# A change to a kernel

A Trainium2 kernel in raw Bass. Each change is traced through the code before it is run; then its result is given, and at the end why.

## The inputs

From the reference program:

~~~python
D_MODEL = 1024
BATCH = 1
SEQ = 256
DEPTH = 2
GRID_W = 64
CTX_LEN = 256
CONV_CH = 256
CONV_WIDTH = 31
NAT_HEADS = 4
NAT_HEAD_DIM = 64
NAT_W = NAT_HEADS * NAT_HEAD_DIM
NAT_KH = 8
NAT_KW = 16
FNET_GROUPS = 4
FNET_GROUP_DIM = 64
FNET_W = FNET_GROUPS * FNET_GROUP_DIM
GQA_Q_HEADS = 8
GQA_KV_HEADS = 2
GQA_HEAD_DIM = 64
GQA_Q_W = GQA_Q_HEADS * GQA_HEAD_DIM
GQA_KV_W = GQA_KV_HEADS * GQA_HEAD_DIM
GQA_WINDOW = 128
GQA_BLOCK = 128
ROPE_BASE = 10000.0
PEER_HEADS = 8
PEER_N_KEYS = 128
PEER_N_EXPERTS = PEER_N_KEYS * PEER_N_KEYS
PEER_TOPK = 16
PEER_D_KEY = 256
PEER_CHUNK = 128
N_BRANCH = 4
LN_EPS = 1e-5
NEG_INF = -1e30
DEEPNORM_ALPHA = (2 * DEPTH) ** 0.25
DEEPNORM_BETA = (8 * DEPTH) ** -0.25
IN_SIZES = (2 * CONV_CH, NAT_W, NAT_W, NAT_W, FNET_W, GQA_Q_W, GQA_KV_W, GQA_KV_W, N_BRANCH * D_MODEL)
IN_TOTAL = sum(IN_SIZES)
kernel_name = "hybrid_parallel_branch_peer_diffusion_block"
_drawn_inputs = setup_inputs
def setup_inputs(seed: int = 0) -> dict:
    key = jax.random.key(seed)
    ks = jax.random.split(key, 28)
    f32 = jnp.float32
    D = D_MODEL
    L = DEPTH
    def nrm(k, shape, s):
        return jax.random.normal(k, shape, f32) * s
    return {
        "x": nrm(ks[0], (BATCH, SEQ, D), 1.0),
        "c": nrm(ks[1], (BATCH, D), 1.0),
        "ctx": nrm(ks[2], (BATCH, CTX_LEN, D), 1.0),
        "c_ctx": nrm(ks[3], (D,), 1.0),
        "w_ada": nrm(ks[4], (L, D, 6 * D), D ** -0.5),
        "b_ada": nrm(ks[5], (L, 6 * D), 0.01),
        "w_in": nrm(ks[6], (L, D, IN_TOTAL), D ** -0.5),
        "b_in": nrm(ks[7], (L, IN_TOTAL), 0.01),
        "conv_w": nrm(ks[8], (L, CONV_WIDTH, CONV_CH), CONV_WIDTH ** -0.5),
        "conv_b": nrm(ks[9], (L, CONV_CH), 0.01),
        "conv_ln_g": 1.0 + nrm(ks[10], (L, CONV_CH), 0.1),
        "conv_ln_b": nrm(ks[11], (L, CONV_CH), 0.01),
        "nat_rpb": nrm(ks[12], (L, NAT_HEADS, 2 * NAT_KH - 1, 2 * NAT_KW - 1), 0.1),
        "gqa_sink": nrm(ks[13], (L, GQA_Q_HEADS), 1.0),
        "w_branch_a": nrm(ks[14], (L, CONV_CH, D), CONV_CH ** -0.5),
        "w_branch_b": nrm(ks[15], (L, NAT_W, D), NAT_W ** -0.5),
        "w_branch_c": nrm(ks[16], (L, FNET_W, D), FNET_W ** -0.5),
        "w_branch_d": nrm(ks[17], (L, GQA_Q_W, D), GQA_Q_W ** -0.5),
        "w_out": nrm(ks[18], (L, D, D), D ** -0.5 * DEEPNORM_BETA),
        "ln1_g": 1.0 + nrm(ks[19], (L, D), 0.1),
        "ln1_b": nrm(ks[20], (L, D), 0.01),
        "peer_wq": nrm(ks[21], (L, D, PEER_HEADS * PEER_D_KEY), D ** -0.5),
        "peer_k1": nrm(ks[22], (L, PEER_HEADS, PEER_N_KEYS, PEER_D_KEY // 2), (PEER_D_KEY // 2) ** -0.5),
        "peer_k2": nrm(ks[23], (L, PEER_HEADS, PEER_N_KEYS, PEER_D_KEY // 2), (PEER_D_KEY // 2) ** -0.5),
        "peer_u": nrm(ks[24], (L, PEER_N_EXPERTS, D), D ** -0.5),
        "peer_v": nrm(ks[25], (L, PEER_N_EXPERTS, D), DEEPNORM_BETA),
        "ln2_g": 1.0 + nrm(ks[26], (L, D), 0.1),
        "ln2_b": nrm(ks[27], (L, D), 0.01),
    }
def setup_inputs(seed=0):
    import zlib
    import numpy as np
    out = dict(_drawn_inputs(seed))
    spreads = {}
    factors = {'b_in': 4.754,
     'conv_b': 16.24,
     'conv_ln_b': 22.208,
     'nat_rpb': 5.342,
     'gqa_sink': 8.0,
     'ln2_b': 2.857}
    for name, (base, spread) in spreads.items():
        noise = np.random.default_rng([zlib.crc32(name.encode()), seed]).standard_normal(out[name].shape)
        drawn = base * np.exp(spread * noise) if base else spread * noise
        out[name] = __import__('jax').numpy.asarray(drawn.astype(out[name].dtype))
    for name, factor in factors.items():
        out[name] = (out[name] * factor).astype(out[name].dtype)
    return out
~~~

## The kernel

This version passes the check below. Parts that the changes do not touch are left out, as marked.

~~~python
import concourse.bass as bass
from concourse import mybir
from contextlib import ExitStack
F32 = mybir.dt.float32
BF16 = mybir.dt.bfloat16
U32 = mybir.dt.uint32
ALU = mybir.AluOpType
ACT = mybir.ActivationFunctionType
AX = mybir.AxisListType.X
D = 1024
P = 128
TOK = 256
TT = TOK // P
KD = D // P
DEPTH = 2
GRID_W = 64
ROWS = TOK // GRID_W
TAPS = 31
DH = 64
# ... lines 20 to 23 left out
KEPT = 3
HEADS, TOPK, NKEY = 8, 16, 128
SEG = 2 * HEADS
# ... lines 27 to 33 left out
R_ADA, R_CB, R_CG, R_CLB, R_GQ, R_CW, R_L1, R_L2, R_END = 50, 98, 100, 102, 104, 108, 170, 186, 202
GRP = 4
SLOTS = 10
QUERY_SLOTS = 8
ZW = 63
NG = TOK // GRP
NR = NG // TT
NW = 3
LEAD = 8
TILE = 2 * D
GATE_A = TILE + 4 * P
GATE_B = TILE + 6 * P
SLOT = GATE_B
WAVE = TT * 2 * TOK + 2 * P + P + 2 * TOK
ADA = 8
ROW_TILES = [(0, i) for i in range(ADA, 24)] + [(1, i) for i in range(24)]
ROW_SLOTS = 6
LAT0, CTX0, LAT1 = 0, 1, 2
class Front:
    def __init__(self, layer, stream, units, own, tiles=tuple(range(TT)), weights=None):
        self.l, self.s, self.units, self.own, self.tiles, self.weights = layer, stream, units, own, tiles, weights
        self.t0, self.nt = tiles[0], len(tiles)
        self.cols = slice(self.t0 * P, (self.t0 + self.nt) * P)
class Back:
    def __init__(self, layer, stream, f, front, early, apart):
        self.l, self.s, self.f, self.front, self.early, self.apart = layer, stream, f, front, early, apart
UNITS_CV = [("T", 0, 0, ("cv", 0)), ("T", 0, 1, ("cv", 1)), ("T", 1, 0, ("cv", 2)), ("T", 1, 1, ("cv", 3))]
UNITS_Q = [("T", 2, 0, ("nq", 0)), ("T", 2, 1, ("nq", 1))]
UNITS_K = [("T", 3, 0, ("nk", 0)), ("T", 3, 1, ("nk", 1))]
UNITS_V = [("N", 4, 0, 0), ("N", 4, 0, 1)]
UNITS_F = [("N", 5, 1, 0), ("N", 5, 1, 1)]
UNITS_GQ = [("Q", 6, 0, ("gq", 0)), ("Q", 6, 1, ("gq", 1)), ("Q", 7, 0, ("gq", 2)), ("Q", 7, 1, ("gq", 3))]
UNITS_GKV = [("T", 8, 0, ("gk", 0)), ("V", 8, 1, 0), ("V", 8, 1, 1)]
# ... lines 67 to 74 left out
KV1B = Front(1, 1, UNITS_K + UNITS_V[1:2] + [UNITS_GKV[0], UNITS_GKV[2]], False, (1,), KV1A)
# ... lines 76 to 78 left out
OF = {LAT0: BL0, CTX0: BC0, LAT1: BL1}
BESIDE = {FC0: BL0, FL1: BC0}
VECTOR_TAPS = (FL0, FC0, FL1,)
ORDER = [LAT0, CTX0, LAT1]
# ... lines 83 to 128 left out
        self.eng, self.sem, self.n = eng, sem, 0
    def add(self, ins):
        self.n += 1
        ins.then_inc(self.sem, 1)
        return ins
    def wait(self):
        self.eng.wait_ge(self.sem, self.n)
    def link(self, ins):
        self.add(ins)
        self.wait()
# ... lines 139 to 141 left out
YB_AT, YB_TILES = (0, 2, 4, 6), (2, 2, 2, 4)
# ... lines 143 to 150 left out
CONV_COUNTS = dict(conv_done=1, cmean=1, csq=1, cvar=1, cstd=1, cnorm=1, ya=1)
# ... lines 152 to 163 stand in the diff
    if r.own:
# ... lines 165 to 170 left out
def build(nc, x, ctx, ccols, cols_c, w_ada, w_rows, w_in, w_gate, w_out, w_q, w_key, b_in, nat_bias, gqa_sink, peer_uv0, peer_uv1,
          ident_c, wave_c, band_c, iota_c, strip_c, out):
    es = ExitStack()
    with es:
        def sb(name, shape, dt=F32):
            return es.enter_context(nc.sbuf_tensor(name, shape, dt))
        def sem(name):
            return es.enter_context(nc.semaphore(name))
        def part(of, at, shape, dt=F32):
            n = 1
            for d_ in shape:
                n *= d_
            v = of[:, at:at + n]
            if dt != F32:
                v = v.bitcast(dt)
            if len(shape) == 2:
                v = v.rearrange("p (a b) -> p a b", a=shape[0])
            elif len(shape) == 3:
                v = v.rearrange("p (a b c) -> p a b c", a=shape[0], b=shape[1])
            return v
        ring = sb("ring", [P, SLOTS, 2 * D])
        silu_c = part(ring[:, QUERY_SLOTS, :], 0, [KD, 32])
        mix = sb("mix", [P, 4 * TILE])
        uT = sb("uT", [P, KD, TOK])
        scratch = sb("scratch", [P, TT, D])
        W = sb("W", [P, NW, SLOT])
        X = sb("X", [P, 2, TT, D])
        xr = sb("xr", [P, 2, D], BF16)
# ... lines 199 to 207 left out
        ident = sb("ident", [P, P])
        band = sb("band", [P, TT, TOK])
# ... lines 210 to 216 stand in the diff
        mod = sb("mod", [P, DEPTH, 2, 48])
        stage_c = sb("stage_c", [P, 2, 2 * P])
        sg = stage_c
        gT = sb("gT", [P, 2, TOK])
        eT = sb("eT", [P, 2, TOK], U32)
# ... lines 222 to 229 left out
        mv = sb("mv", [P, TT, 2])
        sd = sb("sd", [P, TT])
# ... lines 232 to 256 left out
        qT = part(mix, 0, [2, 4, TOK])
        segs = part(mix, TILE, [2, TT, 4 * NKEY])
        xtmp = mix[:, TILE:TILE + D]
        rest = part(mix, 2 * TILE, [TT * 4, NKEY])
        xs = mix[:, 5 * D:8 * D].bitcast(BF16).rearrange("p (t a b) -> p t a b", t=TT, a=3)
# ... lines 262 to 268 left out
        segs_a = part(mix, TILE, [2, 4 * NKEY])
        cand_a = part(mix, TILE + D, [HEADS, PAIRS])
        dec_a = part(mix, TILE, [6, HEADS * TOPK])
        isel_a = part(mix, 2 * TILE - 2 * HEADS * TOPK, [2, HEADS * TOPK])
# ... lines 273 to 276 left out
        segs_b = part(scr, 0, [SEG, NKEY])
# ... lines 278 to 286 left out
        ts = part(small, 1024, [HEADS, TOPK])
        pos = part(small, 1152, [HEADS, TOPK], U32)
        i16f = part(small, 1280, [TT * SEG * TOPK // 2], BF16).rearrange("p (g k) -> p g k", k=TOPK)
        ab = part(small, 1536, [2, HEADS * TOPK], U32)
        abf = part(small, 1792, [HEADS * TOPK], BF16).rearrange("p (e m) -> p e m", e=2)
        junk = ring[:, ROW_SLOTS, :].rearrange("p (h d) -> p h d", h=2)
        crow = ring[:, ROW_SLOTS + 1, :].rearrange("p (s d) -> p s d", s=2)
        nkb, nvf, gvb = [nkb_l, nkb_c], [nvf_l, nvf_c], [gvb_l, gvb_c]
        PS = es.enter_context(nc.psum_tensor("PS", [P, 8 * 512], F32))
        kept_gates = nc.dram_tensor("kept_gates", [KD, P, KEPT * TOK], F32, kind="Internal").ap()
        xrows = nc.dram_tensor("xrows", [3, TT, 2, GRP, NR, 3, D // 2], BF16, kind="Internal").ap()
        def bank(i, a=0, b=512):
            return PS[:, i * 512 + a:i * 512 + b]
        def two(i):
            return PS[:, i * 512:(i + 2) * 512]
# ... lines 302 to 314 left out
        ada_p = sem("ada_product")
        ada_c = sem("ada_copied")
# ... lines 317 to 322 stand in the diff
        mod_s = sem("mod_ready")
        lrow_s = sem("layer_rows_landed")
        bias_s = sem("bias_landed")
        dch_s = sem("vector_chain")
# ... lines 327 to 333 left out
            def at(self, n, v):
                return v + self.base.get(n, 0)
        at_of = {}
# ... lines 337 to 356 left out
        weighed = sem("groups_weighed")
        xr_land = [sem("x_rows_landed0"), sem("x_rows_landed1")]
        xb_s = sem("x_broadcast")
# ... lines 360 to 391 left out
        def x_bank(q, n):
            return 2 * (n % 2) if ORDER[q] == LAT1 and n >= P else 0
# ... lines 394 to 400 left out
# ... lines 401 to 407 stand in the diff
            def wtile(reader, value, *srcs):
                n = len(read_by)
                if n >= NW:
                    sp.wait_ge(*read_by[n - NW])
                read_by.append((reader, value))
                at = 0
                for src in srcs:
                    width = src.shape[-1]
                    sp.dma_start(W[:, n % NW, at:at + width], src).then_inc(w_land[n % NW], 16)
                    at += width
                return n % NW
            def rtile():
# ... lines 420 to 422 left out
                rows_asked[0] += 1
                if n >= ROW_SLOTS:
                    sp.wait_ge(row_done, n - ROW_SLOTS + 1)
                sp.dma_start(ring[:, n % ROW_SLOTS, :], w_rows[n]).then_inc(row_land[n % ROW_SLOTS], 16)
            def layer_rows(l):
                sp.dma_start(brow[:, 0:4 * P], b_in[l, C_NV * P:C_GQ * P].partition_broadcast(P)).then_inc(lrow_s, 16)
                sp.dma_start(brow[:, 4 * P:5 * P],
                             b_in[l, C_GV * P:C_GATE * P].partition_broadcast(P)).then_inc(lrow_s, 16)
                sp.dma_start(sink[:, :], gqa_sink[l].partition_broadcast(P)).then_inc(lrow_s, 16)
# ... lines 432 to 463 left out
            def query_weights(b):
                if b is BL0:
                    sp.wait_ge(row_done, len(ROW_TILES))
# ... lines 467 to 473 stand in the diff
                    for k in range(2):
                        sp.wait_ge(kept_s[k], 8 * KD)
# ... lines 476 to 489 left out
                for t in range(4 * TT if b.apart else 4):
                    wtile(a["wo"], a.at("wo", 2 * t + 2), w_out[l, t % 4])
                    if b is BL0:
# ... lines 493 to 499 stand in the diff
                for t in range(8):
                    wtile(a["wo"], a.at("wo", KD + 2 * t + 2), w_q[l, t])
# ... lines 502 to 526 left out
        def _(pool):
# ... lines 528 to 570 left out
            def back(b):
# ... lines 572 to 580 left out
                if b.apart:
# ... lines 582 to 584 left out
                    if b.early:
# ... lines 586 to 592 stand in the diff
# ... lines 593 to 610 left out
            def ask(n):
# ... lines 612 to 620 left out
                if whole >= SLOTS:
# ... lines 622 to 629 stand in the diff
# ... lines 630 to 638 left out
        def _(pe):
# ... lines 640 to 680 left out
            def row(at, col):
                for k in range(KD):
# ... lines 683 to 694 stand in the diff
# ... lines 695 to 858 left out
            def turned(at, src):
                for k in range(KD):
                    last = T.transpose(bank(at + k // 4, (k % 4) * P, (k % 4 + 1) * P), src(k), ident[:, :])
                return last
            def apart(b, a):
# ... lines 864 to 866 left out
                for m in range(base):
# ... lines 868 to 875 left out
                    last.then_inc(a["wo"], 1)
                    yield "out"
# ... lines 878 to 893 stand in the diff
                    if not tt and u % 2 == 0:
                        pe.wait_ge(query_land[u // 2], query_pass(b))
                    if n >= 2:
# ... lines 897 to 941 stand in the diff
                            pe.wait_ge(a["sel"], a.at("sel", TT))
                            T.transpose(bank(5, 0, P), isel[:, 0, :], ident[:, :])
                            T.transpose(bank(5, P, 2 * P), ts[:, :, :].rearrange("p h k -> p (h k)"), ident[:, :])\
                                .then_inc(a["selT"], 1)
# ... lines 946 to 953 stand in the diff
                def scores(n):
                    br, c, qt = JOBS[n]
                    before = 2 if s == 0 else 1
                    if n >= before:
                        pe.wait_ge(a["sm"], a.at("sm", n - before + 1))
                    rows_ = [slice(e * DH, (e + 1) * DH) for e in range(2)]
                    of_q = (nq, gqk)[br]
                    if br == 0:
                        ks = [nkb[st_][:, c, :] for st_ in ((0, 1) if s == 0 else (1,))]
                    else:
                        ks = [gqk[:, 4, :], gkc[:, :]] if s == 0 else [gkc[:, :]]
                    for m, k_ in enumerate(ks):
                        for e in range(2):
                            last = T.matmul(s_of(s, n, e)[:, m * TOK:(m + 1) * TOK], of_q[rows_[e], c, qt * P:(qt + 1) * P],
                                            k_[rows_[e], :], start=True, stop=True)
                    last.then_inc(a["S"], 1)
# ... lines 970 to 979 left out
                def values(n):
                    br, c, qt = JOBS[n]
                    pe.wait_ge(a["pts"], a.at("pts", n + 1))
                    if n >= 1:
                        pe.wait_ge(a["y"], a.at("y", n))
                    for q in range(nk):
                        st_ = (0, 0, 1, 1)[q] if s == 0 else 1
                        for e in range(2):
                            if br == 0:
                                v_ = nvf[st_][:, q % 2, (2 * c + e) * DH:(2 * c + e + 1) * DH]
                            else:
                                v_ = gvb[st_][:, q % 2, e * DH:(e + 1) * DH]
                            last = T.matmul(PS[e * DH:(e + 1) * DH, 5 * 512:5 * 512 + P], v_,
                                            PT[:, (e * nk + q) * P:(e * nk + q + 1) * P], start=(q == 0), stop=(q == nk - 1))
                    last.then_inc(a["O"], 1)
# ... lines 995 to 1140 left out
                def scores(g):
                    for n in range(4 * g, 4 * g + 4):
                        br, c, qt = JOBS[n]
                        for e, r_ in enumerate(halves()):
                            at = n % 4 * P
                            k_ = nkb_c[r_, c, P:TOK] if br == 0 else gkc[r_, P:TOK]
                            last = T.matmul(bank(2 + 2 * g + e, at, at + P), (nq, gqk)[br][r_, c, qt * P:(qt + 1) * P], k_,
                                            start=True, stop=True)
                    last.then_inc(a["S"], 1)
# ... lines 1150 to 1154 left out
                def values(g):
                    pe.wait_ge(a["pts"], a.at("pts", g + 1))
                    if g == 2:
                        pe.wait_ge(a["y"], a.at("y", 1))
                    for m in range(4):
                        n = 4 * g + m
                        br, c, qt = JOBS[n]
                        T.matmul(bank(g % 2, m * P, (m + 1) * P), first_part(n), ident[:, :], start=True, stop=False)
                        for e in range(2):
                            v_ = nvf_c[:, 1, (2 * c + e) * DH:(2 * c + e + 1) * DH] if br == 0 else gvb_c[:, 1, e * DH:(e + 1) * DH]
                            last = T.matmul(PS[e * DH:(e + 1) * DH, g % 2 * 512 + m * P:g % 2 * 512 + (m + 1) * P], v_,
                                            late_exps(g)[:, 2 * m + e, :], start=False, stop=True)
                    last.then_inc(a["O"], 1)
# ... lines 1168 to 1193 left out
            def experts():
                for q, f in enumerate(ORDER):
# ... lines 1196 to 1210 left out
                    for n in range(TOK):
# ... lines 1212 to 1217 left out
                        for h in range(2):
                            if whole:
                                turns = 1 if n and x_bank(q, n) != x_bank(q, n - 1) else 0
# ... lines 1221 to 1227 stand in the diff
                            weigh(g - 1)
                        if k == GRP - 1 and g % NR == NR - 1:
# ... lines 1230 to 1234 left out
            for s_ in range(2):
                for k in range(KD):
# ... lines 1237 to 1242 stand in the diff
        def _(act):
# ... lines 1244 to 1246 left out
            A(silu_c[:, :, 0:2], cc[:, :, :], ACT.Silu).then_inc(silu_s, 1)
# ... lines 1248 to 1253 stand in the diff
                    act.wait_ge(ada_t, i - 1)
                A(stage_c[:, i % 2, :], bank(pb, 0, 2 * P), ACT.Copy).then_inc(ada_c, 1)
# ... lines 1256 to 1278 left out
            def modulated(u_, l, s, tt, k, at, shift, scale):
                return A(u_[:, k, tt * P:(tt + 1) * P], bank(at + k // 4, (k % 4) * P, (k % 4 + 1) * P), ACT.Identity,
# ... lines 1281 to 1286 stand in the diff
                else:
                    yield from modulate(a, l, s, uK if r is KV0 else uT, 0, 8, r.tiles)
# ... lines 1289 to 1391 left out
            def apart(b, a):
                l, s = b.l, b.s
                def modulate_tile(tt, part_=slice(0, KD)):
# ... lines 1395 to 1398 left out
                    if part_.stop == KD:
                        last.then_inc(a["u_ready"], 1)
                def unit(tt, u):
# ... lines 1402 to 1415 stand in the diff
                    act.wait_ge(a["wo"], a.at("wo", m + 1))
                    A(oT[:, n, tt * P:(tt + 1) * P], out_bank(m), ACT.Copy, scale=mod[:, l, s, 16 + n:17 + n])\
# ... lines 1418 to 1423 left out
# ... lines 1424 to 1453 stand in the diff
                if b.early:
                    for q in range(8):
                        if q == 7:
# ... lines 1457 to 1464 stand in the diff
                act.dma_start(to[1, 1:GRP].rearrange("k r q d -> (k r) q d"), xs[0:last, tt, :, D // 2:D]).then_inc(a[f"xs{tt}"], 16)
                act.dma_start(to[1, 0], xs[last:P, tt, :, D // 2:D]).then_inc(a[f"xs{tt}"], 16)
# ... lines 1467 to 1611 left out
            def residual(f, tt):
                a = at_of["residual", f]
                for q in range(3):
# ... lines 1615 to 1638 stand in the diff
                            if g + 2 < NG:
                                x_rows(f, g + 2)
# ... lines 1641 to 1656 left out
        def _(dve):
# ... lines 1658 to 1676 left out
                stats([X[:, s, tt, :] for tt in tiles], a["stat"], tiles[0])
# ... lines 1678 to 1693 left out
            def row_products():
                dve.wait_ge(crow_s, 2)
                for n, (l, i) in enumerate(ROW_TILES):
                    slot = n % ROW_SLOTS
                    dve.wait_ge(row_land[slot], 16 * (n // ROW_SLOTS + 1))
                    if n:
                        dve.wait_ge(row_done, n)
                    for c in range(2):
                        for s_ in range(2):
                            w_ = ring[:, slot, c * D:(c + 1) * D]
                            last = V.tensor_tensor_reduce(out=w_ if s_ else junk[:, c, :], in0=w_, in1=crow[:, s_, :], scale=1.0, scalar=0.0,
                                                          op0=ALU.mult, op1=ALU.add,
                                                          accum_out=mod[:, l, s_, 2 * i + c:2 * i + c + 1])
# ... lines 1707 to 2016 left out
                    V.tensor_tensor(xtmp, rows_, xs[:, tt, 0, :], ALU.subtract).then_inc(a["xread"], 1)
# ... lines 2018 to 2020 left out
                    V.tensor_copy(xs[:, tt, 2, :], xtmp).then_inc(a["xsplit"], 1)
# ... lines 2022 to 2032 left out
                            dve.sem_inc(a["top"], 1)
# ... lines 2034 to 2117 left out
            def apart(b, a):
                s = b.s
                def summed_row(tt):
                    dve.wait_ge(a["resT"], a.at("resT", tt + 1))
# ... lines 2122 to 2156 stand in the diff
                normed(1)
# ... lines 2158 to 2165 stand in the diff
                    candidates(0, 2 * c, 2, cand_a[:, 2 * c:2 * c + 2, :])
                    top16([(ts[:, h, :], pos[:, h, :], cand_a[:, h, :], cand_rest_a[:, h % 2, :]) for h in (2 * c, 2 * c + 1)])
# ... lines 2168 to 2173 left out
                V.scalar_tensor_tensor(isel_a[:, 0, :], isel_a[:, 0, :], float(NKEY), isel_a[:, 1, :], ALU.mult, ALU.add)\
                    .then_inc(a["idx"], 1)
# ... lines 2176 to 2183 stand in the diff
                dve.wait_ge(a["selT"], a.at("selT", 1))
# ... lines 2185 to 2192 stand in the diff
                none = zero[:, 0:1].to_broadcast([P, P])
# ... lines 2194 to 2294 left out
            for l in range(DEPTH):
# ... lines 2296 to 2301 stand in the diff
        assert woven["pe"].seen == woven["act"].seen == woven["dve"].seen == woven["pool"].seen
# ... lines 2303 to 2351 left out
    row, col = t // GRID_W, t % GRID_W
# ... lines 2353 to 2365 left out
        rows = []
# ... lines 2367 to 2372 left out
        per["w_q"].append(tiles(inputs["peer_wq"][l], 2 * P))
        keys = np.stack([inputs["peer_k1"][l], inputs["peer_k2"][l]], axis=1)
# ... lines 2375 to 2406 left out
~~~

## The check

Each version is built for the chip and then run in the instruction-level simulator with its race detector on. The run must end, and the outputs must be finite and agree with the reference within bounds. A version can fail by a data race, a semaphore race, a deadlock, NaN or inf, wrong values, a read of memory that it has not written, or a refusal by the build. The simulator fills memory that was never written with NaN and refuses most reads of bytes that still belong to an earlier tile.

## Change 1, to the kernel above

~~~diff
--- before.py
+++ after.py
@@ -152,12 +152,15 @@
 PART_COUNTS = dict(pS=12, psm=12, pexp=12, pptp=12, ppts=12, pO=12, py=12)
 EARLY_COUNTS = dict(CONV_COUNTS, gate=32, sig=32, half=2 * KD, part=KD)
 BACK_COUNTS = dict(S=12, sm=12, exp=12, pn=12, ptp=12, pts=12, O=12, y=12, gate=32, merged=32, macc=KD, wo=24, wo_s=24, resT=TT, rsum=TT, rowp=2,
-                   x_mid=TT, urow=TT, xread=TT, xsplit=TT, xs0=48, xs1=48, kT_land=16, sc_ps=8, sc_s=8, top=4, tsub=TT,
+                   x_mid=TT, urow=TT, xread=TT, xsplit=TT, xs0=48, xs1=48, kT_land=16, sc_ps=8, sc_s=8, xcut=0, xless=0, top=4, tsub=TT,
                    texp=TT, sel=TT, selT=TT, sel_s=2 * TT, idx=0, idxT=0, **{**LN_COUNTS, "stat": 2, "std": 2})
 RES_COUNTS = dict(stat=1, std=1, rows2=3, y_mixed=1, y_scaled=1, x_new=1)
 def back_counts(b):
     n = {**BACK_COUNTS, "gate": 16, "merged": 16, **{k: GROUPS for k in ("S", "sm", "exp", "pn", "ptp", "pts", "O", "y")}} if b.early else {**BACK_COUNTS, **CONV_COUNTS, "sig": 32}
-    return {**n, "wo": TT * KD + 32, "wo_s": TT * KD + 32, "stat": 4, "std": 4, "kT_land": 0, "idx": 1, "idxT": 1} if b.apart else n
+    if not b.apart:
+        return n
+    return {**n, "wo": TT * KD + 32, "wo_s": TT * KD + 32, "stat": 4, "std": 4, "kT_land": 0, "idx": 1, "idxT": 1, "rowp": 0,
+            "sc_ps": 16, "sc_s": 16, "xread": 0, "xsplit": 0, "xcut": 3 * TT, "xless": 2 * TT}
 def front_counts(r):
     act = sum(u[0] in "TQ" for u in r.units)
     n = dict(xnT=r.nt, u_ready=r.nt, unit=len(r.units), unit_act=act, unit_dve=len(r.units) - act)
@@ -210,7 +213,8 @@
         iota_b = sb("iota_b", [P, TOPK], BF16)
         iota = sb("iota", [P, TOPK])
         ones = sb("ones", [P, 1])
-        onesb = sb("onesb", [P, P], BF16)
+        onesb = sb("onesb", [P, 1], BF16)
+        less = sb("less", [P, P], BF16)
         cols = sb("cols", [P, DEPTH, R_END])
         cc = sb("cc", [P, KD, 2])
         strips = sb("strips", [P, 2])
@@ -317,6 +321,8 @@
         ada_t = sem("ada_columns")
         crow_p = sem("condition_rows")
         crow_s = sem("condition_rows_copied")
+        lnrow_p = sem("norm_rows")
+        lnrow_s = sem("norm_rows_copied")
         row_land = [sem(f"row_tile_landed{k}") for k in range(ROW_SLOTS)]
         row_done = sem("row_tiles_done")
         query_land = [sem(f"query_weights_landed{k}") for k in range(QUERY_SLOTS)]
@@ -401,7 +407,13 @@
         def out_bank(m):
             return bank(m % (4 if m < KD else 2), 0, P)
         def query_pass(b):
-            return 16 * ([c for c in OF.values() if c.apart].index(b) + 1)
+            return 16 * (apart_turn(b) + 1)
+        def apart_turn(b):
+            return [c for c in OF.values() if c.apart].index(b)
+        def norm_rows(l):
+            return ring[:, SLOTS - 1 - l, :].rearrange("p (r d) -> p r d", r=2)
+        def query_slot(b, t):
+            return (ORDER.index(b.f) * TOK + SLOTS - QUERY_SLOTS + t) % SLOTS
         @block.sync
         def _(sp):
             read_by, rows_asked = [], [0]
@@ -467,7 +479,7 @@
                 else:
                     sp.wait_ge(weighed, ORDER.index(b.f) * NG)
                 for t in range(QUERY_SLOTS):
-                    sp.dma_start(ring[:, t, :], w_q[b.l, t]).then_inc(query_land[t], 16)
+                    sp.dma_start(ring[:, query_slot(b, t), :], w_q[b.l, t]).then_inc(query_land[t], 16)
             def back(b):
                 a, l = at_of["back", b], b.l
                 if b.early:
@@ -493,7 +505,7 @@
                         rtile()
                 assert rows_asked[0] == len(ROW_TILES)
                 if b.apart:
-                    wtile(a["sc_ps"], a.at("sc_ps", 8), w_key[l])
+                    wtile(a["sc_ps"], a.at("sc_ps", 16), w_key[l])
                     if not b.early:
                         query_weights(b)
                     return
@@ -586,7 +598,6 @@
                         for q in range(8):
                             yield "sel"
                         yield TILE_READY
-                    yield "rows"
                     return
                 for q in range(4):
                     yield "sum"
@@ -622,8 +633,8 @@
                     pool.wait_ge(weighed, (whole - SLOTS) // GRP + 1)
                 t = token(n // GRP, n % GRP)
                 slot, _ = slot_of(q, n)
-                if b.apart and n < SLOTS and slot < QUERY_SLOTS:
-                    pool.wait_ge(a["wo"], a.at("wo", TT * KD + 16 + 2 * slot + 2))
+                if b.apart and SLOTS - QUERY_SLOTS <= n < SLOTS:
+                    pool.wait_ge(a["wo"], a.at("wo", TT * KD + 16 + 2 * (n - SLOTS + QUERY_SLOTS) + 2))
                 pool.indirect_dma_start(ring[:, slot, :], None, (peer_uv0, peer_uv1)[b.l],
                                         bass.IndirectOffsetOnAxis(eT[:, f % 2, t:t + 1], 0)).then_inc(expert_land[slot], 16)
             def ask_ahead():
@@ -683,12 +694,17 @@
                     last = T.matmul(bank(at + k // 4, (k % 4) * P, (k % 4 + 1) * P),
                                     col[:, k:k + 1].to_broadcast([P, P]), ident[:, :], start=True, stop=True)
                 return last
+            def norm_rows_made(l, at):
+                for q in range(2):
+                    row(at[q], cols[:, l, R_L1 + q * KD:R_L1 + (q + 1) * KD]).then_inc(lnrow_p, 1)
             front_slots = {}
             def front(r):
                 a = at_of["front", r]
                 u_ = uK if r is KV0 else uT
                 if r is KV0:
                     pe.wait_ge(mod_s, 1)
+                if r is KV1B:
+                    norm_rows_made(1, (2, 6))
                 if r is FL0:
                     for tt in r.tiles:
                         yield "ln"
@@ -878,16 +894,12 @@
                     if m == KD - 1:
                         pe.wait_ge(a["wo_s"], a.at("wo_s", KD))
                         turned(2, lambda k: oT[:, k, 0:P]).then_inc(a["resT"], 1)
-                        row(4, cols[:, l, R_L1:R_L1 + KD]).then_inc(a["rowp"], 1)
-                        row(6, cols[:, l, R_L1 + KD:R_L1 + 2 * KD]).then_inc(a["rowp"], 1)
                     if m == KD + 4:
                         pe.wait_ge(a["xn"], a.at("xn", 1))
                         turned(2, lambda k: scratch[:, 0, k * P:(k + 1) * P]).then_inc(a["xnT"], 1)
                 pe.wait_ge(a["wo_s"], a.at("wo_s", base))
                 turned(0, lambda k: oT[:, k, P:TOK]).then_inc(a["resT"], 1)
                 pe.wait_ge(a["u_ready"], a.at("u_ready", 1))
-                turned(2, lambda k: uT[:, k, 0:P]).then_inc(a["urow"], 1)
-                pe.wait_ge(a["xread"], a.at("xread", 1))
                 keys = part(W[:, arrived(), :], 0, [SEG, NKEY])
                 def unit(tt, u):
                     n = 16 * tt + u
@@ -897,45 +909,60 @@
                         pe.wait_ge(a["wo_s"], a.at("wo_s", base + n - 1))
                     for k in range(KD):
                         w0 = k * 2 * P + u % 2 * P
-                        last = T.matmul(bank(2 + u % 2, 0, P), ring[:, u // 2, w0:w0 + P], uT[:, k, tt * P:(tt + 1) * P],
+                        last = T.matmul(bank(2 + u % 2, 0, P), ring[:, query_slot(b, u // 2), w0:w0 + P], uT[:, k, tt * P:(tt + 1) * P],
                                         start=(k == 0), stop=(k == KD - 1))
                     last.then_inc(a["wo"], 1)
-                def scores(tt, c):
-                    n = 4 * tt + c
-                    pe.wait_ge(a["wo_s"], a.at("wo_s", base + 16 * tt + 4 * c + 4))
-                    if n == 0:
-                        pe.wait_ge(a["x_mid"], a.at("x_mid", TT))
+                def scores(tt, q):
+                    n = 8 * tt + q
+                    pe.wait_ge(a["wo_s"], a.at("wo_s", base + 16 * tt + 2 * q + 2))
                     if n >= 2:
                         pe.wait_ge(a["sc_s"], a.at("sc_s", n - 1))
-                    for j in range(4):
-                        last = T.matmul(bank(4 + c % 2, j * P, (j + 1) * P), qT[:, c % 2, j, tt * P:(tt + 1) * P],
-                                        keys[:, 4 * c + j, :], start=True, stop=True)
+                    for j in range(2):
+                        last = T.matmul(bank(4 + q % 2, j * P, (j + 1) * P), qT[:, q // 2 % 2, q % 2 * 2 + j, tt * P:(tt + 1) * P],
+                                        keys[:, 2 * q + j, :], start=True, stop=True)
                     last.then_inc(a["sc_ps"], 1)
+                def row_turned(tt, at):
+                    turned(at, lambda k: uT[:, k, tt * P:(tt + 1) * P]).then_inc(a["urow"], 1)
+                def row_less(tt, at, q):
+                    pe.wait_ge(a["xcut"], a.at("xcut", 3 * tt + q + 1))
+                    for h in range(2):
+                        last = T.matmul(bank(at + h), less[:, :], xs[:, tt, q, h * 512:(h + 1) * 512], start=False, stop=True)
+                    last.then_inc(a["xless"], 1)
                 for u in range(16):
                     unit(0, u)
-                    if u and u % 4 == 0:
-                        scores(0, u // 4 - 1)
-                    if u == 6:
+                    if u and u % 2 == 0:
+                        scores(0, u // 2 - 1)
+                    if u == 5:
                         pe.wait_ge(a["xn"], a.at("xn", TT))
                         turned(0, lambda k: scratch[:, 1, k * P:(k + 1) * P]).then_inc(a["xnT"], 1)
+                    if u == 8:
+                        row_turned(0, 6)
+                    if u in (10, 12):
+                        row_less(0, 6, u // 2 - 5)
+                pe.wait_ge(a["u_ready"], a.at("u_ready", TT))
                 for u in range(16):
                     unit(1, u)
                     if u == 0:
-                        scores(0, 3)
-                    if u and u % 4 == 0:
-                        scores(1, u // 4 - 1)
-                pe.wait_ge(a["idx"], a.at("idx", 1))
-                T.transpose(bank(6, 0, P), isel_a[:, 0, :], ident[:, :]).then_inc(a["idxT"], 1)
-                scores(1, 3)
-                pe.wait_ge(a["u_ready"], a.at("u_ready", TT))
+                        scores(0, 7)
+                    if u and u % 2 == 0:
+                        scores(1, u // 2 - 1)
+                    if u == 11:
+                        pe.wait_ge(a["xcut"], a.at("xcut", 3))
+                        pe.wait_ge(a["idx"], a.at("idx", 1))
+                        T.transpose(bank(6, 0, P), isel_a[:, 0, :], ident[:, :]).then_inc(a["idxT"], 1)
+                    if u == 13:
+                        pe.wait_ge(a["sel"], a.at("sel", 1))
+                        T.transpose(bank(7, 0, P), ts[:, :, :].rearrange("p h k -> p (h k)"), ident[:, :]).then_inc(a["selT"], 1)
+                scores(1, 7)
                 pe.wait_ge(a["wo_s"], a.at("wo_s", base + 32))
-                turned(2, lambda k: uT[:, k, P:TOK]).then_inc(a["urow"], 1)
-                pe.wait_ge(a["sel"], a.at("sel", 1))
-                T.transpose(bank(7, 0, P), ts[:, :, :].rearrange("p h k -> p (h k)"), ident[:, :]).then_inc(a["selT"], 1)
+                row_turned(1, 2)
+                row_less(1, 2, 0)
+                row_less(1, 2, 1)
                 yield TILE_READY
                 for q in range(LATE):
                     yield "late"
-                pe.wait_ge(a["sc_s"], a.at("sc_s", 8))
+                pe.wait_ge(a["sc_s"], a.at("sc_s", 16))
+                pe.wait_ge(a["xcut"], a.at("xcut", 3 * TT))
                 if b.early:
                     for q in range(8):
                         if q == 7:
@@ -946,8 +973,6 @@
                             pe.wait_ge(a["sel_s"], a.at("sel_s", 2 * TT))
                         yield "sel"
                     yield TILE_READY
-                pe.wait_ge(a["xread"], a.at("xread", TT))
-                yield "rows"
             def back(b):
                 a, l, s = at_of["back", b], b.l, b.s
                 nk = 4 if s == 0 else 2
@@ -1221,7 +1246,7 @@
                                 if whole > turns:
                                     pe.wait_ge(dotted, 2 * (whole - turns) - 1 + h)
                             p0 = 32 * ((k + h) % GRP)
-                            T.matmul(bank(x_bank(q, n) + h), onesb[p0:p0 + 3, :],
+                            T.matmul(bank(x_bank(q, n) + h), onesb[p0:p0 + 3, 0:1].to_broadcast([3, P]),
                                      xr[p0:p0 + 3, g % 2, h * 512:(h + 1) * 512], start=True, stop=True)\
                                 .then_inc(xb_s, 1)
                         if k == 0 and g % NR:
@@ -1237,6 +1262,8 @@
                     last = T.matmul(bank(6 * s_ + k // 4, (k % 4) * P, (k % 4 + 1) * P),
                                     silu_c[:, k, s_:s_ + 1].to_broadcast([P, P]), ident[:, :], start=True, stop=True)
                 last.then_inc(crow_p, 1)
+            pe.wait_ge(crow_s, 2)
+            norm_rows_made(0, (0, 6))
             woven["pe"] = Weave()
             woven["pe"].run(dict(ada=ada, norm=norm, front=front, early=early, part=part_, back=back, residual=residual), experts())
         @block.scalar
@@ -1248,6 +1275,11 @@
             for s_ in range(2):
                 act.wait_ge(crow_p, s_ + 1)
                 A(crow[:, s_, :], two(6 * s_), ACT.Copy).then_inc(crow_s, 1)
+            def norm_rows_kept(l, at):
+                for q in range(2):
+                    act.wait_ge(lnrow_p, 2 * l + q + 1)
+                    A(norm_rows(l)[:, q, :], two(at[q]), ACT.Copy).then_inc(lnrow_s, 1)
+            norm_rows_kept(0, (0, 6))
             def ada_copy(l, i, pb):
                 act.wait_ge(ada_p, i + 1)
                 if i >= 2:
@@ -1281,6 +1313,9 @@
                          scale=mod[:, l, s, scale + k:scale + k + 1], bias=mod[:, l, s, shift + k:shift + k + 1])
             def front(r):
                 a, l, s = at_of["front", r], r.l, r.s
+                if r is KV1B:
+                    act.wait_ge(weighed, 2 * NG)
+                    norm_rows_kept(1, (2, 6))
                 if r is FL0:
                     for tt in r.tiles:
                         yield "ln"
@@ -1402,14 +1437,21 @@
                     n = 16 * tt + u
                     act.wait_ge(a["wo"], a.at("wo", TT * KD + n + 1))
                     A(qT[:, u // 4 % 2, u % 4, tt * P:(tt + 1) * P], bank(2 + u % 2, 0, P), ACT.Copy).then_inc(a["wo_s"], 1)
-                def scores(tt, c):
-                    act.wait_ge(a["sc_ps"], a.at("sc_ps", 4 * tt + c + 1))
-                    if not tt and c >= 2:
-                        act.wait_ge(a["top"], a.at("top", c - 1))
-                    to = segs_b[:, 4 * c:4 * c + 4, :].rearrange("p g n -> p (g n)") if tt else segs_a[:, c % 2, :]
-                    A(to, bank(4 + c % 2), ACT.Copy).then_inc(a["sc_s"], 1)
+                def scores(tt, q):
+                    act.wait_ge(a["sc_ps"], a.at("sc_ps", 8 * tt + q + 1))
+                    if not tt and q >= 4:
+                        act.wait_ge(a["top"], a.at("top", q // 2 - 1))
+                    to = segs_b[:, 2 * q:2 * q + 2, :].rearrange("p g n -> p (g n)") if tt else \
+                        segs_a[:, q // 2 % 2, q % 2 * 2 * NKEY:(q % 2 + 1) * 2 * NKEY]
+                    A(to, bank(4 + q % 2, 0, 2 * NKEY), ACT.Copy).then_inc(a["sc_s"], 1)
+                def row_cut(tt, at, q):
+                    if q:
+                        act.wait_ge(a["xless"], a.at("xless", 2 * tt + q))
+                    else:
+                        act.wait_ge(a["urow"], a.at("urow", tt + 1))
+                    A(xs[:, tt, q, :], two(at), ACT.Copy).then_inc(a["xcut"], 1)
                 def rows_out(tt):
-                    act.wait_ge(a["xsplit"], a.at("xsplit", tt + 1))
+                    act.wait_ge(a["xcut"], a.at("xcut", 3 * tt + 3))
                     stored(b, a, tt)
                 for m in range(TT * KD):
                     tt, n = m // KD, m % KD
@@ -1424,30 +1466,42 @@
                     if m in (KD + 4, KD + 5):
                         modulate_tile(0, slice(4 * (m - KD - 4), 4 * (m - KD - 3)))
                 for u in range(16):
-                    if u == 2:
+                    if u == 1:
                         spread(a, 2, 1, 1)
-                    if u == 5:
+                    if u == 3:
                         spread(a, 3, 1, 1)
                     unit(0, u)
-                    if u and u % 4 == 0:
-                        scores(0, u // 4 - 1)
-                    if u == 6:
+                    if u and u % 2 == 0:
+                        scores(0, u // 2 - 1)
+                    if u == 5:
                         modulate_tile(1)
-                    if u == 12:
+                    if u in (8, 10, 12):
+                        row_cut(0, 6, u // 2 - 4)
+                    if u == 13:
                         rows_out(0)
                 for u in range(16):
                     unit(1, u)
                     if u == 0:
-                        scores(0, 3)
-                    if u and u % 4 == 0:
-                        scores(1, u // 4 - 1)
+                        scores(0, 7)
+                    if u and u % 2 == 0:
+                        scores(1, u // 2 - 1)
+                    if u == 6:
+                        if b.early:
+                            act.wait_ge(xb_s, 2 * ORDER.index(b.f) * TOK)
+                        x_rows(b.f, 0)
+                        x_rows(b.f, 1)
                     if u == 8:
                         exponents(a, 0)
-                act.wait_ge(a["idxT"], a.at("idxT", 1))
-                A(eT[:, b.f % 2, 0:P], bank(6, 0, P), ACT.Copy).then_inc(a["sel_s"], 1)
-                scores(1, 3)
-                act.wait_ge(a["selT"], a.at("selT", 1))
-                A(gT[:, b.f % 2, 0:P], bank(7, 0, P), ACT.Copy).then_inc(a["sel_s"], 1)
+                    if u == 11:
+                        act.wait_ge(a["idxT"], a.at("idxT", 1))
+                        A(eT[:, b.f % 2, 0:P], bank(6, 0, P), ACT.Copy).then_inc(a["sel_s"], 1)
+                    if u == 13:
+                        act.wait_ge(a["selT"], a.at("selT", 1))
+                        A(gT[:, b.f % 2, 0:P], bank(7, 0, P), ACT.Copy).then_inc(a["sel_s"], 1)
+                scores(1, 7)
+                for q in range(3):
+                    row_cut(1, 2, q)
+                rows_out(1)
                 yield TILE_READY
                 for q in range(LATE):
                     yield "late"
@@ -1457,8 +1511,6 @@
                             chosen(b, a, 1, 5)
                         yield "sel"
                     yield TILE_READY
-                rows_out(1)
-                yield "rows"
             def stored(b, a, tt):
                 to, last = xrows[b.f, tt], (GRP - 1) * NR
                 act.dma_start(to[0].rearrange("k r q d -> (k r) q d"), xs[:, tt, :, 0:D // 2]).then_inc(a[f"xs{tt}"], 16)
@@ -1615,24 +1667,19 @@
                     if q == 1:
                         spread(at_of["residual", f, tt], 0, 1)
                     yield "res"
+            def x_rows(f, g):
+                a = at_of["back", OF[f]]
+                if g % NR == 0:
+                    tile = f"xs{g // NR}"
+                    act.wait_ge(a[tile], a.at(tile, 48))
+                for k in range(GRP):
+                    act.dma_start(xr[32 * k:32 * k + 3, g % 2, :].rearrange("q (h d) -> q h d", h=2),
+                                  xrows[f, g // NR, :, k, g % NR].rearrange("h q d -> q h d")).then_inc(xr_land[g % 2], 16)
             def experts():
                 for q, f in enumerate(ORDER):
                     behind = {LAT0: CTX0}.get(f)
-                    def x_rows(f, g):
-                        a = at_of["back", OF[f]]
-                        if g % NR == 0:
-                            tile = f"xs{g // NR}"
-                            act.wait_ge(a[tile], a.at(tile, 48))
-                        for k in range(GRP):
-                            act.dma_start(xr[32 * k:32 * k + 3, g % 2, :].rearrange("q (h d) -> q h d", h=2),
-                                          xrows[f, g // NR, :, k, g % NR].rearrange("h q d -> q h d")).then_inc(xr_land[g % 2], 16)
                     for n in range(TOK):
                         g, k = n // GRP, n % GRP
-                        if n == 0 and f != CTX0:
-                            if q:
-                                act.wait_ge(xb_s, 2 * q * TOK)
-                            x_rows(f, 0)
-                            x_rows(f, 1)
                         if k == GRP - 1:
                             act.wait_ge(summed, q * NG + g + 1)
                             A(ge[:, g % 2, :], hdot[:, g % 2, :], ACT.Gelu).then_inc(gelu_s, 1)
@@ -2122,35 +2169,24 @@
                     V.scalar_tensor_tensor(scratch[:, tt, :], X[:, s, tt, :], ALPHA, two(2 - 2 * tt), ALU.mult, ALU.add)\
                         .then_inc(a["rsum"], 1)
                 def middle(tt):
-                    dve.wait_ge(a["rowp"], a.at("rowp", 1))
+                    dve.wait_ge(lnrow_s, 2 * b.l + 2)
                     dve.wait_ge(a["stat"], a.at("stat", 2 * tt + 1))
-                    ch.add(V.scalar_tensor_tensor(scratch[:, tt, :], scratch[:, tt, :], mv[:, tt, 0:1], two(4), ALU.subtract, ALU.mult))
+                    ch.add(V.scalar_tensor_tensor(scratch[:, tt, :], scratch[:, tt, :], mv[:, tt, 0:1], norm_rows(b.l)[:, 0, :], ALU.subtract, ALU.mult))
                     spread(a, 2 * tt, 1, tt)
-                    dve.wait_ge(a["rowp"], a.at("rowp", 2))
-                    V.scalar_tensor_tensor(X[:, s, tt, :], scratch[:, tt, :], sd[:, tt:tt + 1], two(6), ALU.mult, ALU.add)\
+                    ch.wait()
+                    V.scalar_tensor_tensor(X[:, s, tt, :], scratch[:, tt, :], sd[:, tt:tt + 1], norm_rows(b.l)[:, 1, :], ALU.mult, ALU.add)\
                         .then_inc(a["x_mid"], 1)
                     dve.wait_ge(a["x_mid"], a.at("x_mid", tt + 1))
                     stats([X[:, s, tt, :]], a["stat"], tt)
                 def normed(tt):
                     spread(a, 2 * tt + 1, 1, tt)
                     normalised(scratch[:, tt, :], X[:, s, tt, :], tt).then_inc(a["xn"], 1)
-                def split(tt):
-                    rows_, spare = two(2), xtmp if tt else scratch[:, 0, :]
-                    dve.wait_ge(a["urow"], a.at("urow", tt + 1))
-                    ch.link(V.tensor_copy(xs[:, tt, 0, :], rows_))
-                    V.tensor_tensor(spare, rows_, xs[:, tt, 0, :], ALU.subtract).then_inc(a["xread"], 1)
-                    dve.wait_ge(a["xread"], a.at("xread", tt + 1))
-                    ch.link(V.tensor_copy(xs[:, tt, 1, :], spare))
-                    ch.link(V.tensor_tensor(spare, spare, xs[:, tt, 1, :], ALU.subtract))
-                    V.tensor_copy(xs[:, tt, 2, :], spare).then_inc(a["xsplit"], 1)
-                    dve.wait_ge(a["xsplit"], a.at("xsplit", tt + 1))
                 summed_row(0)
                 dve.wait_ge(a["rsum"], a.at("rsum", 1))
                 stats([scratch[:, 0, :]], a["stat"], 0)
                 middle(0)
                 normed(0)
                 summed_row(1)
-                split(0)
                 dve.wait_ge(a["rsum"], a.at("rsum", TT))
                 stats([scratch[:, 1, :]], a["stat"], 1)
                 middle(1)
@@ -2158,8 +2194,8 @@
                 if b is BL0:
                     ch.link(V.tensor_copy(iota_b[:, :], iota[:, :]))
                 for c in range(4):
-                    dve.wait_ge(a["sc_s"], a.at("sc_s", c + 1))
                     for g in (4 * c, 4 * c + 2):
+                        dve.wait_ge(a["sc_s"], a.at("sc_s", g // 2 + 1))
                         top16([(v16[:, g + e, :], i16[:, g + e, :], segs_a[:, c % 2, (g % 4 + e) * NKEY:(g % 4 + e + 1) * NKEY],
                                 rest_a[:, e, :]) for e in range(2)])
                     dve.sem_inc(a["top"], 1)
@@ -2176,8 +2212,7 @@
                 weighted(a, 0)
                 yield TILE_READY
                 for q in range(LATE):
-                    if q % 2 == 0:
-                        dve.wait_ge(a["sc_s"], a.at("sc_s", 4 + q // 2 + 1))
+                    dve.wait_ge(a["sc_s"], a.at("sc_s", 8 + q + 1))
                     top16([(v16[:, SEG + 2 * q + e, :], i16[:, SEG + 2 * q + e, :], segs_b[:, 2 * q + e, :], rest_a[:, e, :])
                            for e in range(2)])
                     yield "late"
@@ -2185,8 +2220,6 @@
                 ch.link(V.tensor_copy(i16f[:, SEG:2 * SEG, :], i16[:, SEG:2 * SEG, :]))
                 if b.early:
                     yield from selection(a, 1, isel)
-                split(1)
-                yield "rows"
             def part_(b):
                 a = at_of["part", b]
                 dve.wait_ge(bias_s, 16 * (b.l + 1))
@@ -2296,6 +2329,7 @@
                 ch.add(V.tensor_scalar(qcols[:, l, 0:2], cols[:, l, 4:6], SCALE, None, ALU.mult))
                 ch.add(V.tensor_scalar(qcols[:, l, 2:6], cols[:, l, R_GQ:R_GQ + 4], SCALE, None, ALU.mult))
                 ch.add(V.tensor_scalar(cols[:, l, C_GATE:R_ADA], cols[:, l, C_GATE:R_ADA], 0.5, None, ALU.mult))
+            ch.add(V.tensor_scalar(less[:, :], ident[:, :], -1.0, None, ALU.mult))
             ch.wait()
             woven["dve"] = Weave()
             woven["dve"].run(dict(ada=ada, norm=norm, front=front, early=early, part=part_, back=back, residual=residual), experts())
~~~

### Trace

1. The hunks in order.
   - Counts: `xcut`, `xless` added; for `b.apart`, `sc_ps`/`sc_s` become 16, `xread`/`xsplit`/`rowp` become 0.
   - `onesb` shrinks to `[P, 1]`; `less` `[P, P]` BF16 is new.
   - Semaphores `lnrow_p` and `lnrow_s` are new.
   - Helpers `norm_rows(l)` (ring slot `SLOTS - 1 - l`), `query_slot(b, t)` and `apart_turn` are new.
   - SP: query weights go to `query_slot(b, t)`; the key tile is released at `sc_ps` 16.
   - Pool: the `rows` yield goes; asks n = 2..9 wait for query units.
   - PE: `norm_rows_made`; `apart` loses its `rowp` rows; scores become 8 per tile (banks 4, 5); `row_turned`/`row_less` use banks 6, 7 (tile 0) and 2, 3 (tile 1); the transposes of `isel_a` and `ts` move; `onesb` is broadcast.
   - ACT: `norm_rows_kept` writes the ring; `row_cut` writes `xs`; `rows_out` and `x_rows` move.
   - DVE: `middle` reads `norm_rows(b.l)`; `split` goes; `sc_s` waits change; `less` is written in the setup.

2. Which slots do the query weights take? `query_slot` is `(ORDER.index(b.f) * TOK + SLOTS - QUERY_SLOTS + t) % SLOTS`.
   - BL0 (LAT0, index 0): (0 + 2 + t) % 10, so t = 0 gives 2, t = 3 gives 5, t = 7 gives 9.
   - LAT1 (index 2): (512 + 2 + t) % 10, so t = 0 gives 4, t = 4 gives 8, t = 7 gives 1.
   
   The pool side agrees: ask n of LAT0 lands in slot n, and n = 2..9 waits for `wo` at unit pair n - 2, the readers of that slot. Asks 0 and 1 use slots 0 and 1, which hold no query weights. That arithmetic is consistent.

3. Which slots do the norm rows take? `ring[:, SLOTS - 1 - l, :]` is slot 9 for layer 0 and slot 8 for layer 1. Slot 9 is also `query_slot(BL0, 7)`, and slot 8 is `query_slot` for LAT1 at t = 4. So is the DMA of `w_q[0, 7]` ordered after the last read of the layer-0 rows? The readers are DVE `middle(0)` and `middle(1)`: `..., norm_rows(b.l)[:, 0, :], ALU.subtract, ALU.mult` and `norm_rows(b.l)[:, 1, :]`.

4. What holds the DMA back? `query_weights(BL0)` has `sp.wait_ge(row_done, len(ROW_TILES))` (40), then all eight `dma_start`s, and these lines are fully printed. Before it, SP issues the key tile, whose `wtile` waits on `read_by[n - 3]`. The output tiles of an apart back are t = 0..7 (`4 * TT`), with value `2 * t + 2`; the third back from the key tile is t = 5, so the wait is `wo` >= 12.
   - `wo` 12 is the end of PE product m = 11. `resT` 2 comes only after m = 15, from `turned(0, lambda k: oT[:, k, P:TOK])`, behind `wo_s` at `base`.
   - DVE `summed_row(1)` waits for `resT` 2, then `rsum`, `stats`, then `middle(1)` reads slot 9. So `wo` 12 does not imply that read.

5. Could `row_done` 40 come after `middle(1)`? `row_products` runs on DVE. In `apart`, DVE goes from `summed_row(0)` to `normed(1)` and on to the first `sc_s` wait with no printed yield. That wait needs `scores(0, 0)`, which needs `unit(0, 0)`, which waits for `query_land`, which needs `row_done` 40. If the 40th row product were queued behind that stretch, the kernel would hang. So `row_done` 40 is reached before the stretch containing `middle(1)`, and nothing in SP's waits follows `middle`. The DMA write of slot 9 and the DVE reads are unordered: an SBUF race. If the DMA lands first, the LN1 gain and bias are replaced by query weights.

6. The same question for layer 1. ACT writes slot 8 after `act.wait_ge(weighed, 2 * NG)`; SP writes slot 8 after `sp.wait_ge(weighed, ORDER.index(b.f) * NG)`, also 2 * NG for LAT1, if that back takes this path (its call site for an early back is left out). Both are released by the same event, with no printed wait between them.

7. Slot 8 in BL0 also held `silu_c`. Its PE readers are the `ada` products and `crow` products; the `crow` reads precede `crow_s`, on which `row_products` waits, and the `ada` products read W tiles that must be released before the many later `wtile`s. No fault is shown there.

8. Does `row_less` subtract? `turned` makes four fp32 transposes per bank at column blocks 0, 128, 256 and 384. Then `T.matmul(bank(at + h), less[:, :], ..., start=False, stop=True)` should add -xs. The Trainium skill's PSUM page says a first-of-group write clears the written bits of the whole 2 KiB bank on the written quadrants, then sets only its own columns. The fp32 transposes reuse banks that hold older products, and where the written bits are still set an fp32 write without that flag would add to them, so each transpose likely carries the flag.
   - After four transposes only columns 384..511 have the bit set. At q = 0, columns 0..383 are overwritten by -xs0 instead of becoming x - xs0; `row_cut` then stores xs1 = -xs0.
   - At q = 1 all bits are set: -xs0 - xs1 = 0, so xs2 = 0. The three parts sum to 0 in three quarters of the columns. The expert dot products then see a wrong x: finite, wrong values.

9. Score pacing. PE `scores(tt, q)` has n = 0..15 and waits for `sc_s` n - 1 from n = 2; with two banks, n = 2 needs copy 1. ACT at tile 0, q = 4 waits for `top` 1, which DVE raises after `sc_s` 2 and later `sc_s` 4 (g = 0, 2 give 1, 2; c = 1 gives 3, 4). `segs_a` half 0 is free after c = 0, and q = 4 writes that half. Tile 1: DVE waits 8 + q + 1, reaching 16 if `LATE` is 8. No cycle.

10. `xcut`/`xless`: ACT cuts at u = 8, 10, 12; PE turns at 8 and subtracts at 10 and 12, waiting for `xcut` 1 and 2. Cut q waits for `xless` q. Counts are 3 and 2 per tile, matching the table. The `isel_a` transpose into bank 6 waits for `xcut` 3, so bank 6 has been read.

11. Operands: `onesb[p0:p0 + 3, 0:1].to_broadcast([3, P])` is a step-0 stationary operand of 3 partitions with one bf16 column, the form `row` already uses in fp32. `less` is written by DVE from `ident` and followed by `ch.wait()`; its PE readers sit behind long chains through DVE results. These close.

12. Weighing. The slot 9 overlap is met in BL0, before any expert output exists, and no schedule gives it an ordering. The lost written bits would spoil the values later. Ring slot 9, with query weights and norm rows at once, decides: a data race is expected first.

Verdict before the run: it fails with a data race (chance of passing: 3 in 100).

### Result

The version failed with a data race.

~~~text
RaceCondition: Single-core race (core 0)
WRITE(ring) without proper synchronization with prior op READ(ring) which is DVE instruction #675, but this WRITE is only synchronized with DVE instructions through #674. The current op is SDMA packets on HWDGE queue of SP (qSPDynamicHW) engines 0,1,2,3,4,5,6,7,8,9,10,11,12,13,14,15 (#105 on engine 0).
Prior Instruction I-16632 : DVE TensorScalarPtr wait:S[stat]>=3 out=[dt.float32@scratch_set:[[2048, 128], [1, 1024]]] in=[dt.float32@scratch_set:[[2048, 128], [1, 1024]], dt.float32@mv_set:[[4, 128], [1, 1]], dt.float32@ring_set+18432:[[20480, 128], [1, 1024]]] op0=AluOpType.subtract reverse0=False op1=AluOpType.mult reverse1=False apply_transpose=False is_tensor_scalar_addr=False is_scalar_tensor_tensor=True is_tensor_tensor_scan=False negate_second_output=False  update:S[vector_chain]++1
Current Instruction I-235 :  SP DMACopy out=[dt.float32@ring_set+18432:[[20480, 128], [1, 2048]]] in=[dt.float32@in_w_q_set+1835008:[[2048, 128], [1, 2048]]] queue=qSPDynamicHW mode=Copy oob_is_err=True cce_op=AluOpType.bypass single_packet=False ant_dge_precooked=True  update:S[query_weights_landed7]+=16
~~~

## Trying a fix

Steps 3 to 5 found it: DVE #675 (`stat`>=3) is `middle(1)` reading slot 9, offset 18432, beside the SP write raising `query_weights_landed7`. A repair can wait for `x_mid` there. Layer 1 (step 6) moves to slot 2, outside its query slots. Step 8 also holds: one start per bank.

~~~diff
--- before.py
+++ after.py
@@ -412,5 +412,5 @@
             return [c for c in OF.values() if c.apart].index(b)
         def norm_rows(l):
-            return ring[:, SLOTS - 1 - l, :].rearrange("p (r d) -> p r d", r=2)
+            return ring[:, (SLOTS - 1, 2)[l], :].rearrange("p (r d) -> p r d", r=2)
         def query_slot(b, t):
             return (ORDER.index(b.f) * TOK + SLOTS - QUERY_SLOTS + t) % SLOTS
@@ -480,4 +480,7 @@
                     sp.wait_ge(weighed, ORDER.index(b.f) * NG)
                 for t in range(QUERY_SLOTS):
+                    if b is BL0 and t == QUERY_SLOTS - 1:
+                        a = at_of["back", b]
+                        sp.wait_ge(a["x_mid"], a.at("x_mid", TT))
                     sp.dma_start(ring[:, query_slot(b, t), :], w_q[b.l, t]).then_inc(query_land[t], 16)
             def back(b):
@@ -923,5 +926,8 @@
                     last.then_inc(a["sc_ps"], 1)
                 def row_turned(tt, at):
-                    turned(at, lambda k: uT[:, k, tt * P:(tt + 1) * P]).then_inc(a["urow"], 1)
+                    for k in range(KD):
+                        last = T.matmul(bank(at + k // 4, (k % 4) * P, (k % 4 + 1) * P), uT[:, k, tt * P:(tt + 1) * P],
+                                        ident[:, :], start=(k % 4 == 0), stop=True)
+                    last.then_inc(a["urow"], 1)
                 def row_less(tt, at, q):
                     pe.wait_ge(a["xcut"], a.at("xcut", 3 * tt + q + 1))
~~~

`x_mid` at TT follows both reads of slot 9. It needs only query tile 0, issued before the wait, so no cycle appears. In layer 1 the queries take slots 4 to 9, 0 and 1; the gather into slot 2 likely waits for indices made after `middle(1)`. Identity products keep all columns' written bits for `row_less`. Risks: the unguarded PE write of banks 2 and 6 in `KV1B`, ACT's earlier `xs` writes, and left-out waits. Chance of passing: 60 in 100.

The patched version stopped with an error in the simulator.

~~~text
RuntimeError: I-4945: start=False matmul into PS outside an open accumulation group in that PSUM bank (none started, already stopped, or the data belongs to another group): missing start=True?
~~~

### A second try, on top of the first

The ring race no longer stops the run; the patch for the written bits fell short. The message names an unstarted or stopped group on PS, without its line. In the new `row_turned`, block k = 0 has `start=True, stop=True`, then k = 1 has `start=False`: likely I-4945. `row_less` from the change repeats the slip, accumulating at full width after the stopped turns. A repair can open each group, add to it and stop it before another starts in its bank. The printed `values(g)` does so per 128 columns: `ident` product first, then `start=False` products. So `row_turned` returns to closed transposes, and `row_less` rebuilds each block from `uT`, subtracting part 0 for q = 0 and parts 0 and 1 for q = 1. `xcut` already orders each rebuild after the ACT read, and `xless` still rises once per call.

~~~diff
--- before.py
+++ after.py
@@ -926,12 +926,12 @@
                     last.then_inc(a["sc_ps"], 1)
                 def row_turned(tt, at):
-                    for k in range(KD):
-                        last = T.matmul(bank(at + k // 4, (k % 4) * P, (k % 4 + 1) * P), uT[:, k, tt * P:(tt + 1) * P],
-                                        ident[:, :], start=(k % 4 == 0), stop=True)
-                    last.then_inc(a["urow"], 1)
+                    turned(at, lambda k: uT[:, k, tt * P:(tt + 1) * P]).then_inc(a["urow"], 1)
                 def row_less(tt, at, q):
                     pe.wait_ge(a["xcut"], a.at("xcut", 3 * tt + q + 1))
-                    for h in range(2):
-                        last = T.matmul(bank(at + h), less[:, :], xs[:, tt, q, h * 512:(h + 1) * 512], start=False, stop=True)
+                    for k in range(KD):
+                        to = bank(at + k // 4, (k % 4) * P, (k % 4 + 1) * P)
+                        T.matmul(to, uT[:, k, tt * P:(tt + 1) * P], ident[:, :], start=True, stop=False)
+                        for p in range(q + 1):
+                            last = T.matmul(to, less[:, :], xs[:, tt, p, k * P:(k + 1) * P], start=False, stop=(p == q))
                     last.then_inc(a["xless"], 1)
                 for u in range(16):
~~~

Every start now has its additions on the same 128 columns before the next start, so no cleared bit is used. The parts become x - xs0 and x - xs0 - xs1, and the counts 2 and 3 per tile stand. `uT` is likely untouched until the tile ends. Risks: a rule on mixing fp32 and bf16 products in one group, and the still unreached layer 1 rows, whose PE write of banks 2 and 6 has no printed wait. Chance of passing: 66 in 100.

The patched version passed the check.

The run passed, so the `x_mid` wait and closed groups fit the check; neither the slot 2 move nor the `row_less` rebuild was run alone, and no chip was used. "#675 (`stat`>=3) is `middle(1)`" is false: `scratch` and `mv` at offset 0 are tile 0, so `middle(0)`. "One start per bank" agrees with the written bits of step 8, but the `start=False` blocks it gave are likely what the simulator refused; the passing patch starts every block. That the layer 1 gather into slot 2 and the PE write of banks 2 and 6 in `KV1B` are ordered rests on left-out lines. It cures the race, giving up an early load of `w_q[0, 7]` and adding products.

## Why change 1 failed

The prior read is the first operation of `middle(0)`: for tile 1, `scratch` would show an offset of 1024 and `mv` one of 2. Its `stat` wait is then 1 plus a base of 2 that `a.at` adds. The new wait for `x_mid` at `TT` covers both tiles' reads.

The rule, from the message, is that a write needs an ordering after earlier reads of its bytes. Before the change, the gain and bias rows stood in PSUM, `two(4)` and `two(6)`, and the query weights in slots 0 to 7, so the load touched nothing that `middle` read.

The second message gives its own rule, as the simulator applies it to products written like this one: a product with `start=False` is refused when, as the message puts it, it is outside an open accumulation group in its bank (none started, already stopped, or the data belongs to another group).

The Trainium skill's architecture page says engines meet only through semaphores, so on a chip the rows could be overwritten before the read (not run).

The trace in hindsight. The forecast of a data race was right. Steps 3 to 5 decided it: slot 9 holds both, and SP has no printed wait behind `middle`. The message names a read in `middle(0)`, which step 3 lists as a reader but step 4 does not trace; step 5's "DVE reads" covers it. Step 7's release of the `ada` readers, step 9's `LATE` of 8 and step 11's "long chains" are not closed by printed lines. Step 6's slot 8 clash is likely and was never reported; the patched version uses slot 2, outside LAT1's query slots. Step 8's lost bits rest on an inferred flag and were never reported as wrong values; the patched version opens and stops a group for each block. Steps 8 and 12 expect finite, wrong values there and miss the simulator's rule: by the second message, the `start=False` products of the change's `row_less` would likely be refused before any values were compared.

To carry over. When a long-lived row is parked in a slot of a shared ring, compute the slot of every other user that may write while the row is still to be read, and for each match find the wait that puts the new write behind the last read.
